# A change to a kernel

A Trainium2 kernel in raw Bass. Each change is traced through the code before it is run; then its result is given, and at the end why.

## The inputs

From the reference program:

~~~python
D_MODEL = 1024
BATCH = 1
SEQ = 1024
DEPTH = 1
DEC_BATCH = 8
DEC_SEQ = 16
PAST_LEN = 512
CHUNK = 64
N_META = 16
EPS = 1e-6
POOL_GROUPS = 4
POOL_WINDOWS = (2, 4, 8, 16)
POOL_GROUP_DIM = D_MODEL // POOL_GROUPS
POOL_WIDTH = POOL_GROUPS * POOL_GROUP_DIM
POOL_STATE = max(POOL_WINDOWS) - 1
N_HEADS = 8
N_KV_HEADS = 2
HEAD_DIM = D_MODEL // N_HEADS
KV_REP = N_HEADS // N_KV_HEADS
Q_WIDTH = N_HEADS * HEAD_DIM
KV_WIDTH = N_KV_HEADS * HEAD_DIM
N_IDX_HEADS = 4
IDX_DIM = 64
IDX_TOPK = 256
IDX_W_SCALE = (N_IDX_HEADS * IDX_DIM) ** -0.5
ATTN_SCALE = HEAD_DIM ** -0.5
QUERY_BLOCK = 128
ROPE_THETA = 500000.0
ROT_FRACTION = 4
IN_WIDTHS = (POOL_WIDTH, Q_WIDTH, KV_WIDTH, KV_WIDTH, N_IDX_HEADS * IDX_DIM, IDX_DIM, N_IDX_HEADS, D_MODEL, D_MODEL)
SPLIT_POINTS = tuple(int(s) for s in np.cumsum(IN_WIDTHS)[:-1])
IN_WIDTH = sum(IN_WIDTHS)
N_EXPERT_GROUPS = 4
EXPERTS_PER_GROUP = 8
N_EXPERTS = N_EXPERT_GROUPS * EXPERTS_PER_GROUP
EXPERT_TOPK = 2
def setup_inputs(seed: int = 0) -> dict:
    key = jax.random.key(seed)
    ks = jax.random.split(key, 22)
    def nrm(k, shape, scale=1.0):
        return jax.random.normal(k, shape, jnp.float32) * scale
    return {
        'x_prompt': nrm(ks[0], (BATCH, SEQ, D_MODEL)),
        'x_sample': nrm(ks[1], (DEC_BATCH, DEC_SEQ, D_MODEL)),
        'cache_k': nrm(ks[2], (DEPTH, DEC_BATCH, N_META + PAST_LEN, N_KV_HEADS, HEAD_DIM)),
        'cache_v': nrm(ks[3], (DEPTH, DEC_BATCH, N_META + PAST_LEN, N_KV_HEADS, HEAD_DIM)),
        'cache_idx_k': nrm(ks[4], (DEPTH, DEC_BATCH, N_META + PAST_LEN, IDX_DIM)),
        'state_pool': nrm(ks[5], (DEPTH, DEC_BATCH, POOL_STATE, POOL_WIDTH)),
        'meta_tokens': nrm(ks[6], (N_META, D_MODEL)),
        'norm_mix_g': 1.0 + nrm(ks[7], (DEPTH, D_MODEL), 0.01),
        'norm_ffn_g': 1.0 + nrm(ks[8], (DEPTH, D_MODEL), 0.01),
        'norm_final_g': 1.0 + nrm(ks[9], (D_MODEL,), 0.01),
        'w_in': nrm(ks[10], (DEPTH, D_MODEL, IN_WIDTH), D_MODEL ** -0.5),
        'w_pool': nrm(ks[11], (DEPTH, POOL_GROUPS, POOL_GROUP_DIM, POOL_GROUP_DIM), POOL_GROUP_DIM ** -0.5),
        'pool_scale': 1.0 + nrm(ks[12], (DEPTH, POOL_WIDTH), 0.01),
        'w_attn_out': nrm(ks[13], (DEPTH, Q_WIDTH, D_MODEL), Q_WIDTH ** -0.5),
        'w_out': nrm(ks[14], (DEPTH, D_MODEL, D_MODEL), D_MODEL ** -0.5),
        'w_router_group': nrm(ks[15], (DEPTH, D_MODEL, N_EXPERT_GROUPS), D_MODEL ** -0.5),
        'b_router_group': nrm(ks[16], (DEPTH, N_EXPERT_GROUPS), 0.01),
        'w_router_expert': nrm(ks[17], (DEPTH, D_MODEL, N_EXPERTS), D_MODEL ** -0.5),
        'b_router_expert': nrm(ks[18], (DEPTH, N_EXPERTS), 0.01),
        'w_expert_gate': nrm(ks[19], (DEPTH, N_EXPERTS, D_MODEL, D_EXPERT), D_MODEL ** -0.5),
        'w_expert_up': nrm(ks[20], (DEPTH, N_EXPERTS, D_MODEL, D_EXPERT), D_MODEL ** -0.5),
        'w_expert_down': nrm(ks[21], (DEPTH, N_EXPERTS, D_EXPERT, D_MODEL), D_EXPERT ** -0.5),
    }
def setup_inputs(seed=0):
    import zlib
    import numpy as np
    out = dict(_drawn_inputs(seed))
    spreads = {}
    factors = {}
    for name, (base, spread) in spreads.items():
        noise = np.random.default_rng([zlib.crc32(name.encode()), seed]).standard_normal(out[name].shape)
        drawn = base * np.exp(spread * noise) if base else spread * noise
        out[name] = jnp.asarray(drawn.astype(out[name].dtype))
    for name, factor in factors.items():
        out[name] = (out[name] * factor).astype(out[name].dtype)
    return out
~~~

## The kernel

This version passes the check below. Parts that the changes do not touch are left out, as marked.

~~~python
import math
from contextlib import ExitStack
import numpy as np
import concourse.bass as bass
from concourse import mybir
F32 = mybir.dt.float32
F32R = mybir.dt.float32r
BF16 = mybir.dt.bfloat16
I32 = mybir.dt.int32
U32 = mybir.dt.uint32
ALU = mybir.AluOpType
ACT = mybir.ActivationFunctionType
AX = mybir.AxisListType
P = 128
D = 1024
KD = D // P
# ... lines 17 to 22 left out
NT = NPT + 1
COLS = META + SEQ + DEC_B * DEC_S
TOK = COLS - META
# ... lines 26 to 35 left out
POOL_STATE = 15
C_Z, C_Q, C_KV, C_IDX, C_GA, C_GB = 0, 1024, 2048, 2560, 2884, 3908
# ... lines 38 to 43 stand in the diff
MASKED = -3.0e38
TAKEN = -3.4e38
# ... lines 46 to 56 left out
def build(nc, a):
    ctx = ExitStack()
    with ctx:
        def sb(name, shape, dt=F32):
            return ctx.enter_context(nc.sbuf_tensor(name, shape, dt))
        def sem(name):
            return ctx.enter_context(nc.semaphore(name))
        def sems(name, n):
            return [sem(f"{name}{i}") for i in range(n)]
# ... lines 66 to 125 left out
        with ExitStack() as index_stage:
            index_stage.enter_context(nc.sbuf_tensor("h_and_high_first", [P, 2 * KD * COLS + 2 * KD * 256], F32))
            idx_stage = index_stage.enter_context(nc.sbuf_tensor("index_stage", [P, 4, 1, IDXW], F32))
        with ExitStack() as slots_h:
            for q in range(1, 3):
                e_rest[q] = slots_h.enter_context(nc.sbuf_tensor(f"expert_rest{q}", [P, 2, KD, P], F32R))
                slots_h.enter_context(nc.sbuf_tensor(f"down_of_slot{q}", [P, D], F32))
            rowsT_lo = slots_h.enter_context(nc.sbuf_tensor("rowsT_lo", [P, 2, KD, P], F32R))
        RH = sb("region_h", [P, 9344])
        with ExitStack() as out_weights_lo:
            w_out_lo = out_weights_lo.enter_context(nc.sbuf_tensor("w_out_lo", [P, KD, D], F32R))
        e_high = [None] * 2
        with ExitStack() as expert_parts:
            expert_parts.enter_context(nc.sbuf_tensor("gathered_first", [P, 3072], F32))
# ... lines 140 to 145 stand in the diff
        with ExitStack() as merged:
            merged.enter_context(nc.sbuf_tensor("slot_first", [P, 4096], F32))
            m_hi = [merged.enter_context(nc.sbuf_tensor(f"merged_hi{q}", [P, KD, P], F32R)) for q in range(2)]
            m_lo = [merged.enter_context(nc.sbuf_tensor(f"merged_lo{q}", [P, KD, P], F32R)) for q in range(2)]
        with ExitStack() as slots_w:
            for q in (0, 3):
                e_rest[q] = slots_w.enter_context(nc.sbuf_tensor(f"expert_rest{q}", [P, 2, KD, P], F32R))
                slots_w.enter_context(nc.sbuf_tensor(f"down_of_slot{q}", [P, D], F32))
            e_high[0] = slots_w.enter_context(nc.sbuf_tensor("expert_high0", [P, 2, KD, P], F32R))
        with ExitStack() as first_group:
# ... lines 156 to 161 left out
        RW = sb("region_w", [P, 8192])
        def view(r, off, *dims):
            n = int(np.prod(dims))
            v = r[:, off:off + n]
            if len(dims) == 2:
                v = v.rearrange("p (a b) -> p a b", a=dims[0])
            if len(dims) == 3:
                v = v.rearrange("p (a b c) -> p a b c", a=dims[0], b=dims[1])
            return v
        sm_at = [0]
        def sm(*dims):
            off = sm_at[0]
            sm_at[0] += int(np.prod(dims))
            assert sm_at[0] <= 510
            return view(small, off, *dims)
# ... lines 177 to 180 left out
        iota4 = consts[:, K_I4:K_I4 + NG]
        siota = consts[:, K_SI:K_SI + 1]
        overthr = consts[:, K_THR:K_THR + OVER_J]
        repb = cbf[:, 0:8 * P].rearrange("p (b m) -> p b m", b=8)
        upper = cbf[:, 8 * P:9 * P]
# ... lines 186 to 192 stand in the diff
        mx1 = sm(8)
        nmx = sm(8)
        rsum = sm(8)
        rinv = sm(8)
        m8 = sm(2, 8)
        tnrm = sm(NT + 1, 2)
        fnrm = sm(NT, 2)
        mhalf = sm(1)
        vjunk = sm(1)
        eps_col = sm(1)
        froot = sm(NT + 1, 1)
        pjunk = sm(3)
# ... lines 205 to 258 left out
        PB = [view(RT, 1520, REP, 1040), view(RT, 5680, REP, 1040)]
        PB_FIRST = [RW[:, 4096 + 1040 * r:4096 + 1040 * (r + 1)] for r in range(3)] + [RW[:, 0:1040]]
        PT = view(RT, 9840, 3, 512)
# ... lines 262 to 267 left out
        wao_raw = [RK[:, 7168 - 3072 * q:7168 - 3072 * q + D].rearrange("p (k n) -> p k n", k=KD) for q in range(3)]
        mT = view(RH, 0, NT, KD, P)
        wout = view(RT, 0, KD, D)
        sB = view(RT, 8192, 2, TOK)
# ... lines 272 to 279 stand in the diff
        NSLOT = len(eslot)
        def e_gate(s):
# ... lines 282 to 286 left out
        hg = view(RT, 0, 3, D)
        hgT = view(RT, 3072, 2, KD, P)
        silu = view(RT, 5120, 2, P)
        actT = view(RT, 5376, 2, P)
        act_rows = view(RT, 10752, 2, P)
        ysb = view(RT, 5632, 3, D)
        y2 = [view(RW, 2048 * i, 2, D) for i in range(4)] + [view(RT, 8704, 2, D)] + [view(RQ, 2048 * i, 2, D) for i in range(4)]
# ... lines 294 to 304 left out
        r_lg = rtile(40)
# ... lines 306 to 320 left out
        r_rb = rtile(NE)
# ... lines 322 to 330 left out
        onehots = rtile(NT + 1, NE, dt=BF16)
        a_bf = rtile(NT, NE, dt=BF16)
# ... lines 333 to 338 left out
        bank = [ctx.enter_context(nc.psum_tensor(f"bank{i}", [P, 512], F32)) for i in range(8)]
        uA_d = nc.dram_tensor("gated_pool_scratch", (KD, P, TOK), F32, kind="Internal").ap()
        sB_d = nc.dram_tensor("gate_b_scratch", (KD, P, TOK), F32, kind="Internal").ap()
        h2_d = nc.dram_tensor("ffn_input_scratch", (TOK, D), F32, kind="Internal").ap()
# ... lines 343 to 461 left out
        x_in = sems("token_rows_in", NX)
        g1_in = sem("gmix_in")
        const_in = sem("const_in")
        late_in = sem("late_const_in")
# ... lines 466 to 468 left out
        stage_in = sems("w_stage_in", 4)
        idx_in = sems("index_weights_or_rows_in", 4)
# ... lines 471 to 481 left out
        wao_in = sems("w_attn_out_in", 3)
        wao_high = sem("late_w_high")
        wao_low = sem("late_w_rest")
        wp_in = sems("w_pool_in", 2)
# ... lines 486 to 491 left out
        nat_out = sems("nat_out", 6)
# ... lines 493 to 501 left out
        st_in = sems("pool_state_in", 2)
        win_done = sem("windows_done")
        pool_out = sems("pool_rows_out", 2)
        u_done = sem("gated_pool_done")
        u_out = sems("gated_pool_out", 2)
        sb_out = sems("gate_b_out", 2)
        kb_in = sems("cache_in", 3)
# ... lines 509 to 522 left out
        mu_in = sems("gated_pool_in", 2)
        sbi_in = sems("gate_b_in", 2)
# ... lines 525 to 529 left out
        m_high = sem("merged_high")
        m_low = sem("merged_rest")
        o7_done = sem("out_proj_done")
# ... lines 533 to 542 stand in the diff
        eexp_in = sem("expert_exp_wanted")
        eexp_done = sem("expert_exp_done")
# ... lines 545 to 556 left out
        ew_in = sems("expert_weights_in", NSLOT)
        hg_in = sems("rows_gathered", 3)
# ... lines 559 to 569 left out
        y_out = sems("y_out", 3)
# ... lines 571 to 588 left out
        def _(sp):
# ... lines 590 to 656 left out
            def load_x2(t):
                sp.dma_start(x2[:, t, :], a["xa"][META + P * t:META + P * (t + 1), :]).then_inc(tile_in[t], 16)
# ... lines 659 to 686 left out
            sp.dma_start(gffn, a["gffn"]).then_inc(g2_in, 16)
# ... lines 688 to 698 left out
            for t in range(NT - 1):
                if t in (3, 6):
# ... lines 701 to 708 stand in the diff
            sp.wait_ge(hg_in[0], 16)
            for e in range(5, NSLOT):
# ... lines 711 to 727 left out
            for t in range(NT):
                sp.wait_ge(fin_ready, t + 1)
                dst = a["o_y"][t * P:(t + 1) * P, :] if t < NPT else a["o_ys"]
                sp.dma_start(dst, x2[:, t, :]).then_inc(fin_out, 16)
# ... lines 732 to 738 left out
        def _(pe):
# ... lines 740 to 847 left out
            pe.wait_ge(ix_low, len(LOW_AT))
            pe.wait_ge(kic_in, 16)
# ... lines 850 to 856 stand in the diff
                pe.wait_ge(wp_in[g % 2], 16 * (g // 2 + 1))
                for cc in range(2):
# ... lines 859 to 878 left out
            def qk(x, r, m):
# ... lines 880 to 903 left out
                else:
# ... lines 905 to 908 left out
                    mm(b[:, 0:c1 - c0], repb[:, i, :], sbias[:, c0:c1], start=True, stop=False,
                       skip_group_check=True)
# ... lines 911 to 924 left out
            def p_values(x, j):
# ... lines 926 to 932 left out
                if j == nb - 1:
                    mm(out[:, :].rearrange("p (r t) -> p r t", r=REP)[:, :, CHUNK:P], values, PTC,
                       start=False, stop=True, skip_group_check=True).then_inc(a_o, 1)
# ... lines 936 to 949 left out
            def s_values(x):
# ... lines 951 to 955 left out
                for gg in range(KVH):
                    for j in range(5):
                        src = PT[:, t % 3, j * P:(j + 1) * P] if j < 4 else PT[:, (t + 1) % 3, 0:P]
                        last = mm(ob[:, 64 * gg:64 * gg + 64], v[:, j, gg * HD:(gg + 1) * HD],
                                  src[:, 64 * gg:64 * gg + 64], start=(j == 0), stop=(j == 4),
                                  skip_group_check=True)
# ... lines 962 to 1006 left out
            def out_half(t, hf, k0, k1):
                u = 2 * t + hf
                bk, cs = bank[4 + hf][:, :], slice(hf * 512, (hf + 1) * 512)
                hi, lo = m_hi[t % 2], m_lo[t % 2]
                if k0 == 0 and u >= 2:
                    pe.wait_ge(x2_ready, u - 1)
                for k in range(k0, k1):
                    mm(bk, hi[:, k, :], w_out_hi[:, k, cs], start=(k == 0), stop=False, skip_group_check=True)
                    mm(bk, hi[:, k, :], w_out_lo[:, k, cs], start=False, stop=False, skip_group_check=True)
                    last = mm(bk, lo[:, k, :], w_out_hi[:, k, cs], start=False, stop=(k == KD - 1), skip_group_check=True)
                if k1 == KD:
                    last.then_inc(o7_done, 1)
            def out_half_first(hf):
                bk, cs = bank[4 + hf][:, :], slice(hf * 512, (hf + 1) * 512)
                for k in range(KD):
                    pe.wait_ge(wao_high, KD * (1 + hf) + k + 1)
                    mm(bk, m_hi[0][:, k, :], w_out_hi[:, k, cs], start=(k == 0), stop=False, skip_group_check=True)
                pe.wait_ge(m_low, 1)
                for k in range(KD):
                    mm(bk, m_lo[0][:, k, :], w_out_hi[:, k, cs], start=False, stop=False, skip_group_check=True)
                for k in range(KD):
                    pe.wait_ge(wao_low, KD * (1 + hf) + k + 1)
                    last = mm(bk, m_hi[0][:, k, :], w_out_lo[:, k, cs], start=False, stop=(k == KD - 1), skip_group_check=True)
                last.then_inc(o7_done, 1)
            def x2_trans(t, hf):
# ... lines 1032 to 1054 stand in the diff
                for q in range(2):
                    last = mm(bank[2][:, 0:2 * NE], r_at_place[:, q, :], r_entry[:, t % 2, q, :], start=(t == 0 and q == 0),
                              stop=(t == NT - 1 and q == 1), skip_group_check=True)
# ... lines 1058 to 1063 left out
            for t in range(1, NT):
                pe.wait_ge(m_high, t + 1)
                pe.wait_ge(m_low, t + 1)
                if t >= 3:
# ... lines 1068 to 1081 stand in the diff
                out_half(t, 1, k1, KD)
            x2_trans(NT - 1, 1)
# ... lines 1084 to 1088 left out
            mm(bank[1][:, P:P + NE], onesb, onehots[:, NT, :], start=True, stop=True).then_inc(rank_done, 1)
# ... lines 1090 to 1113 left out
            def gate_up_split(e):
# ... lines 1115 to 1126 left out
                for k in range(KD):
                    last = mm(out, rowsT_lo[:, par, k, :], high[:, :, k, :], start=False, stop=(k == KD - 1),
                              skip_group_check=True)
# ... lines 1130 to 1166 left out
            for t in range(1, NT, 2):
                pe.wait_ge(tile_in[t], tile_seen[t] + 32)
                for hf in range(2):
# ... lines 1170 to 1172 left out
                    mm(b, ident, x2[:, t, cs], start=False, stop=True).then_inc(y1_pe, 1)
        @block.scalar
        def _(act):
            cp = nc.scalar.copy
            act.dma_start(consts[:, :], a["consts"][:, 0:K_END]).then_inc(const_in, 16)
            act.dma_start(gmix, a["gmix"]).then_inc(g1_in, 16)
            def square1(tt):
# ... lines 1180 to 1183 left out
                nc.scalar.activation(sqj[0:rows, :], xin[tt % NX][0:rows, :], ACT.Square, scale=1.0 / 32.0,
                                     accum_out=tnrm[0:rows, tt, 0:1]).then_inc(ms1_ready, 1)
# ... lines 1186 to 1191 left out
            def split_hi(n, m0=0, m1=None):
# ... lines 1193 to 1196 left out
                for m in range(m0, W_STEPS[n] if m1 is None else m1):
                    s = W_AT[n] + m
                    act.wait_ge(*staged(s))
                    cp(w_hi(n)[:, kk * m:kk * (m + 1), :], stage(s if s < KD else s % 4, kk, wd)).then_inc(w_hi_done, 1)
            def evac_nat(key):
# ... lines 1202 to 1205 left out
                if kind == "v":
                    cp(vS[:, tt, :], bk[:, 0:256]).then_inc(pj_evac, 1)
                    return
                nbuf_free(RI[key])
                cp(nbuf[0:rows, RI[key] % 6, :], bk[0:rows, 0:256]).then_inc(pj_evac, 1)
# ... lines 1211 to 1322 left out
            for n, (kind, b, _, _) in enumerate(PIECES):
# ... lines 1324 to 1326 left out
                for cc in range(2):
# ... lines 1328 to 1338 left out
                    for j, (c0, c1) in enumerate(COL3 if kind == "z" else TOK3):
                        u = U[kind, b, (cc, j)]
                        act.wait_ge(pj_done, u + 1)
                        if kind == "z":
                            cp(zT[:, cc, c0:c1], bank[u % 4][:, 0:c1 - c0]).then_inc(pj_evac, 1)
# ... lines 1344 to 1360 left out
            def tevac(x, j):
# ... lines 1362 to 1364 left out
                if kind == "p" and j == trs_of(x) - 1:
                    late = bank[3 + t % 2][0:CHUNK, :].rearrange("p (r t) -> p r t", r=REP)[:, :, CHUNK:P]
                    cp(PTC[0:CHUNK, :, :], late).then_inc(a_te, 1)
                elif kind == "p":
                    rows = key_tile(x, j)[1]
                    cp(PT[0:rows, t % 3, :], bank[3 + t % 2][0:rows, :]).then_inc(a_te, 1)
                elif j == 0:
                    cp(PT[:, t % 3, :], bank[3 + t % 2][:, :]).then_inc(a_te, 1)
                else:
                    cp(PT[0:32, t % 3, 0:P], bank[3 + t % 2][0:32, 0:P]).then_inc(a_te, 1)
            def wao_upper(c):
# ... lines 1376 to 1378 left out
                cp(wao_hi[c % 3][:, :, :], wao_raw[c % 3]).then_inc(wao_high, 1)
            def q_upper(x):
# ... lines 1381 to 1383 left out
                cp(qh[:, :, :], qT[:, hs, ts_]).then_inc(qk_high, 1)
            def first_group_steps(i):
                if i == 29:
# ... lines 1387 to 1390 left out
                    for m, (c0, c1) in enumerate(KEY_CHUNKS):
                        cp(k_hi_first[m][:, :], kT[:, 0, c0:c1]).then_inc(qk_high, 1)
                if i in (33, 34, 36, 37):
                    expo(PG[0], (33, 34, 36, 37).index(i))
                if i == 36:
                    act.wait_ge(pj_done, NU)
                    for c0, c1 in KEY_CHUNKS:
                        cp(k_hi[:, 1, c0:c1], kT[:, 1, c0:c1]).then_inc(qk_high, 1)
# ... lines 1399 to 1403 left out
            for st in STEPS[1:]:
# ... lines 1405 to 1408 left out
                for j in range(nb):
# ... lines 1410 to 1412 left out
                    if st == 0 and j == 3:
                        for m, (c0, c1) in enumerate(KEY_CHUNKS):
                            cp(k_hi[:, 0, c0:c1], k_hi_first[m][:, :]).then_inc(qk_high, 1)
# ... lines 1416 to 1426 left out
                    expo(S_STEP[st], 0)
            for c in range(1, KD):
# ... lines 1429 to 1443 stand in the diff
                act.wait_ge(eexp_in, t + 1)
                nc.scalar.activation(r_ex, r_dv, ACT.Exp).then_inc(eexp_done, 1)
            def merged_upper(t):
                if t >= 2:
                    act.wait_ge(o7_done, 2 * t - 2)
                cp(m_hi[t % 2][:, :, :], mT[:, t, :, :]).then_inc(m_high, 1)
            def wout_upper(hf):
                for k in range(KD):
                    cp(w_out_hi[:, k, hf * 512:(hf + 1) * 512], wout[:, k, hf * 512:(hf + 1) * 512]).then_inc(wao_high, 1)
# ... lines 1453 to 1462 left out
            for t in range(1, NT + 1):
# ... lines 1464 to 1477 left out
                else:
                    act.wait_ge(rstd_ready, NT)
                    act.wait_ge(h2_scaled, 1)
                    nc.scalar.activation(h2_last, h2_last, ACT.Copy, scale=tnrm[:, NT - 1, 1:2]).then_inc(h2_ready, 1)
                    act.wait_ge(h2_ready, NT)
                    act.dma_start(h2_d[(NT - 1) * P:NT * P, :], h2_last).then_inc(h2_last_out, 16)
# ... lines 1484 to 1486 left out
            def expert_upper(e):
# ... lines 1488 to 1490 left out
                cp(e_high[e % 2][:, 0, :, :], e_gate(e % NSLOT)).then_inc(wao_high, 1)
                cp(e_high[e % 2][:, 1, :, :], e_up(e % NSLOT)).then_inc(wao_high, 1)
            def rows_upper(e):
                for hf in range(2):
# ... lines 1495 to 1497 left out
                    cp(rowsT_hi[:, e % 2, 4 * hf:4 * hf + 4, :],
                       bank[4 + hf][:, :].rearrange("p (k t) -> p k t", k=4)).then_inc(te_evac, 1)
            def second_half(y):
                act.wait_ge(dn_done, y + 1)
                if y >= 3:
                    act.wait_ge(y_out[y % 3], 16 * (y // 3))
# ... lines 1504 to 1511 stand in the diff
            for e in range(NE):
                act.wait_ge(gu_done, e + 1)
# ... lines 1514 to 1523 left out
                cp(actT[:, e % 2, :], bank[6 + e % 2][:, 2 * P:3 * P]).then_inc(actT_ready, 1)
# ... lines 1525 to 1539 left out
            for t in range(NT):
# ... lines 1541 to 1546 left out
                else:
                    for hf in (1, 0):
                        act.wait_ge(y1_pe, t + 1 - hf)
                        nc.scalar.activation(fsq[:, t % 2, hf * 512:(hf + 1) * 512], bank[t - 1 + hf][:, :], ACT.Square,
                                             scale=1.0 / 32.0, accum_out=fnrm[:, t, hf:hf + 1]).then_inc(fms_ready, 1)
# ... lines 1552 to 1560 left out
        def _(dve):
            tt = nc.vector.tensor_tensor
            ts = nc.vector.tensor_scalar
            stt = nc.vector.scalar_tensor_tensor
            dve_n = [0]
            def link(ins):
                dve_n[0] += 1
                ins.then_inc(dve_c, 1)
                dve.wait_ge(dve_c, dve_n[0])
            def h_rows(tt):
# ... lines 1571 to 1573 left out
                stt(out=x, in0=x, scalar=tnrm[0:rows, tt, 1:2], in1=gmix[0:rows, :],
                    op0=ALU.mult, op1=ALU.mult).then_inc(hn_ready, 1)
            def h_rest(tt):
                c0, rows = tcols(tt)
                for hf in range(2):
                    dve.wait_ge(h_high, 2 * tt + hf + 1)
                    nc.vector.tensor_tensor(h_lo[:, 4 * hf:4 * hf + 4, c0:c0 + rows],
                        bank[6 + hf][:, :].rearrange("p (k t) -> p k t", k=4)[:, :, 0:rows],
                        h_hi[:, 4 * hf:4 * hf + 4, c0:c0 + rows].bitcast(F32), ALU.subtract).then_inc(h_ready, 1)
            def split_lo(n, m0, m1):
                wd = PIECES[n][3]
                kk = KD // W_STEPS[n]
                for m in range(m0, m1):
                    s = W_AT[n] + m
                    dve.wait_ge(w_hi_done, s + 1)
                    tt(w_lo(n)[:, kk * m:kk * (m + 1), :], stage(s if s < KD else s % 4, kk, wd),
                       w_hi(n)[:, kk * m:kk * (m + 1), :].bitcast(F32), ALU.subtract).then_inc(w_lo_done, 1)
            def index_rest(tt_):
                for key in IDX_KEYS[tt_]:
# ... lines 1593 to 1595 left out
                    if key[0] == "ki":
                        tt(ki_lo[:, c0:c0 + rows], bk[:, 0:rows], ki_hi[:, c0:c0 + rows].bitcast(F32),
                           ALU.subtract).then_inc(ix_low, 1)
# ... lines 1599 to 1629 left out
            for s, (i, (c0, c1), h) in enumerate(SCU):
# ... lines 1631 to 1633 left out
                if h == 0:
                    ts(dst, rel[:, s % NREL, 0:c1 - c0], w, None, ALU.mult).then_inc(sc_acc, 1)
                else:
                    dve.wait_ge(sc_acc, s)
                    stt(out=dst, in0=rel[:, s % NREL, 0:c1 - c0], scalar=w, in1=dst,
                        op0=ALU.mult, op1=ALU.add).then_inc(sc_acc, 1)
# ... lines 1640 to 1654 left out
            def bias_of(i):
                if i == 8:
                    ts(sbias[:, :], sc_s[:, 0:SK], BETWEEN, NEG_BIAS, ALU.is_gt, ALU.mult).then_inc(selected, 1)
# ... lines 1658 to 1671 left out
            def ttr(x, r):
# ... lines 1673 to 1677 left out
                for m, (c0, c1) in enumerate(ch):
                    n = S_AT[x] + r * len(ch) + m
                    dve.wait_ge(a_s, n + 1)
                    add = sc[i][:, c0:c1] if kind == "p" else zero[:, 0:c1 - c0]
                    nc.vector.tensor_tensor_reduce(out=probs_of(x, r)[:, c0:c1], in0=logits_bank(x, n)[:, 0:c1 - c0], in1=add,
                                                   scale=1.0, scalar=MASKED, op0=ALU.add, op1=ALU.max,
# ... lines 1684 to 1690 left out
                ts(stat(x, r, "neg"), src, -ATTN_SCALE, None, ALU.mult).then_inc(a_max, 1)
            def scale(x, r):
# ... lines 1693 to 1695 left out
                ts(p, p, stat(x, r, "inv"), None, ALU.mult).then_inc(a_p, 1)
            def oevac(x):
# ... lines 1698 to 1709 left out
                tt(lo, src, hi.bitcast(F32), ALU.subtract).then_inc(a_oe, 1)
# ... lines 1711 to 1713 left out
            def q_rest(x):
                qh, (hs, ts_), n = q_at(x)
                dve.wait_ge(qk_high, high_at(n))
                tt(o_hi[:, hs, ts_], qT[:, hs, ts_], qh[:, :, :].bitcast(F32), ALU.subtract).then_inc(qk_low, 1)
            q_rest(PG[0])
            for m, (c0, c1) in enumerate(KEY_CHUNKS):
                dve.wait_ge(qk_high, m + 2)
                tt(k_lo[:, 0, c0:c1], kT[:, 0, c0:c1], k_hi_first[m][:, :].bitcast(F32), ALU.subtract).then_inc(qk_low, 1)
# ... lines 1722 to 1749 left out
            for c in range(KD):
                dve.wait_ge(sbi_in[c % 2], 16 * (c // 2 + 1))
                dve.wait_ge(mu_in[c % 2], 16 * (c // 2 + 1))
                for j, (c0, c1) in enumerate(TOK3):
# ... lines 1754 to 1757 left out
                    tt(mtmp[:, u % 2, :], bank[u % 4][:, 0:384], sB[:, c % 2, c0:c1], ALU.mult).then_inc(b6_evac, 1)
                    dve.wait_ge(b6_evac, u + 1)
                    part = mT[:, c0 // P:c1 // P, c, :]
                    tt(part, part, mtmp[:, u % 2, :].rearrange("p (t x) -> p t x", x=P), ALU.add).then_inc(m_ready, 1)
            def resid(t, hf):
                dve.wait_ge(tile_in[t], tile_seen[t] + 16)
# ... lines 1764 to 1780 stand in the diff
                link(nc.vector.tensor_copy(r_gsel, r_i8g[:, 0:1]))
                link(ts(r_mk, iota4, r_gsel, None, ALU.is_equal))
                link(ts(r_mk2, r_mk, 1.0, 3.0e38, ALU.subtract, ALU.mult))
                link(tt(r_em, r_lg[:, 8:8 + NE].rearrange("p (a b) -> p a b", a=NG),
                        r_mk2.unsqueeze(2).to_broadcast([P, NG, EPG]), ALU.add))
                link(nc.vector.max(r_m8e, r_emf))
                link(nc.vector.max_index(r_i8e, r_m8e, r_emf))
                tt(r_dv, r_m8e[:, 1:2], r_m8e[:, 0:1], ALU.subtract).then_inc(eexp_in, 1)
# ... lines 1789 to 1791 left out
                link(tt(a_bf[:, t, :], r_oh[:, t, 0:NE], r_oh[:, t, NE:2 * NE], ALU.add))
                tt(onehots[:, t + 1, :], onehots[:, t, :], a_bf[:, t, :], ALU.add).then_inc(hot_ready, 1)
                dve.wait_ge(gexp_done, t + 1)
                dve.wait_ge(eexp_done, t + 1)
                link(ts(r_den, r_ex, 1.0, r_gs, ALU.add, ALU.mult))
                link(nc.vector.reciprocal(pairs[:, t, 0, 1:2], r_den))
                link(tt(pairs[:, t, 1, 1:2], pairs[:, t, 0, 1:2], r_ex, ALU.mult))
                if t >= 2:
                    dve.wait_ge(listed, t - 1)
                for q in range(2):
                    tt(r_entry[:, t % 2, q, :].rearrange("p (e w) -> p e w", w=2),
                       r_oh[:, t, q * NE:(q + 1) * NE].unsqueeze(2).to_broadcast([P, NE, 2]),
# ... lines 1804 to 1810 stand in the diff
                                                        accum_out=r_rank[:, t, q:q + 1]))
                if t >= 1:
# ... lines 1813 to 1817 left out
                link(stt(out=r_pos, in0=r_rank[:, t, :], scalar=float(NE), in1=r_if[:, t, :], op0=ALU.mult, op1=ALU.add))
# ... lines 1819 to 1822 left out
            def merged_rest(t):
# ... lines 1824 to 1826 left out
                tt(m_lo[t % 2][:, :, :], mT[:, t, :, :], m_hi[t % 2][:, :, :].bitcast(F32),
                   ALU.subtract).then_inc(m_low, 1)
            merged_rest(0)
            for hf in range(2):
                for k in range(KD):
# ... lines 1832 to 1853 stand in the diff
            found = bank[2][:, 0:2 * NE].rearrange("p (e w) -> p e w", w=2)
            link(ts(heads[:, :, 0], found[:, :, 0], float(SENT), None, ALU.add))
            ts(gidx, heads[:, :, 0], 1, None, ALU.logical_shift_right).then_inc(gidx_ready, 1)
            nc.vector.tensor_copy(pos_w[:, :, 1], found[:, :, 1])
# ... lines 1858 to 1865 stand in the diff
                link(nc.vector.tensor_tensor_scan(f_cum, f_one, f_flag.rearrange("p a b -> p (a b)"), 0.0, ALU.mult, ALU.add))
                link(ts(f_junk, f_cum, siota, 0.0, ALU.is_le, ALU.add, accum_out=f_id))
                link(nc.vector.tensor_copy(over_i[:, 0:1], f_id))
                nc.vector.tensor_copy(over_i[:, 1:2], f_cum[:, NE * OVER_J - 1:NE * OVER_J]).then_inc(over_ready, 1)
            def act_of(par):
                tt(actT[:, par, :], silu[:, par, :], bank[6 + par][:, P:2 * P], ALU.mult).then_inc(act_ready, 1)
            def expert_lower(e):
                for h, raw in ((0, e_gate(e % NSLOT)), (1, e_up(e % NSLOT))):
                    dve.wait_ge(wao_high, 3 * KD + 2 * e + h + 1)
                    tt(e_rest[e % NSLOT][:, h, :, :], raw, e_high[e % 2][:, h, :, :].bitcast(F32),
                       ALU.subtract).then_inc(wao_low, 1)
            def rows_lower(e):
                for hf in range(2):
                    dve.wait_ge(te_evac, 2 * e + hf + 1)
                    ks = slice(4 * hf, 4 * hf + 4)
                    tt(rowsT_lo[:, e % 2, ks, :], bank[4 + hf][:, :].rearrange("p (k t) -> p k t", k=4),
                       rowsT_hi[:, e % 2, ks, :].bitcast(F32), ALU.subtract).then_inc(rows_low, 1)
            def first_half(y):
# ... lines 1884 to 1886 left out
                ts(ysb[:, y % 3, 0:512], bank[2 * (y % 2)][:, :], pos_w[:, y, 1:2], None, ALU.mult).then_inc(y_ready, 1)
# ... lines 1888 to 1891 left out
            for e in range(NE):
# ... lines 1893 to 1895 left out
                tt(act_rows[:, e % 2, :], silu[:, e % 2, :], bank[6 + e % 2][:, P:2 * P], ALU.mult).then_inc(act_ready, 1)
# ... lines 1897 to 1907 left out
            with dve.If(n_over > 0):
                with dve.Fori(0, n_over) as it:
# ... lines 1910 to 1915 left out
                    ts(ysb[:, 0, 512:1024], bank[1][:, :], pos_w_o[:, 1:2], None, ALU.mult).then_inc(y_ready, 1)
            dve.wait_ge(gfin_in, 16)
            def combine(t):
                dve.wait_ge(tile_in[t], tile_seen[t] + 32)
                link(tt(x2[:, t, :], y2[t][:, 0, :], x2[:, t, :], ALU.add))
                tt(x2[:, t, :], y2[t][:, 1, :], x2[:, t, :], ALU.add).then_inc(y1_done, 1)
            def final(t):
                dve.wait_ge(frstd_ready, t + 1)
                link(nc.vector.reciprocal(froot[:, t, :], froot[:, t, :]))
                if t % 2 == 0:
                    stt(out=x2[:, t, :], in0=x2[:, t, :], scalar=froot[:, t, :], in1=gfin,
                        op0=ALU.mult, op1=ALU.mult).then_inc(fin_ready, 1)
# ... lines 1928 to 1942 left out
        def _(pool):
            tt = nc.gpsimd.tensor_tensor
            pool_n = [0]
            def link(ins):
                pool_n[0] += 1
                ins.then_inc(pool_c, 1)
                pool.wait_ge(pool_c, pool_n[0])
            link(nc.gpsimd.memset(mhalf, -0.5))
            link(nc.gpsimd.memset(eps_col, EPS))
            def split_lo(n):
                wd = PIECES[n][3]
                kk = KD // W_STEPS[n]
                for m in range(W_STEPS[n]):
                    s = W_AT[n] + m
                    pool.wait_ge(w_hi_done, s + 1)
                    tt(w_lo(n)[:, kk * m:kk * (m + 1), :], stage(s if s < KD else s % 4, kk, wd),
                       w_hi(n)[:, kk * m:kk * (m + 1), :].bitcast(F32), ALU.subtract).then_inc(w_lo_done, 1)
# ... lines 1960 to 1999 left out
            def rstd1(t):
                pool.wait_ge(ms1_ready, t + 1)
                rstd(tnrm, t, tcols(t)[1]).then_inc(rstd1_ready, 1)
# ... lines 2003 to 2005 left out
            for i in range(11):
                if i + 2 < 10:
                    rstd1(i + 2)
                if i == 2:
                    pool.dma_start(kiC[:, :, 0:CACHE], a["kiC"].rearrange("q p s -> p q s")).then_inc(kic_in, 16)
                    pool.dma_start(cbf_raw[:, :], a["cbf"]).then_inc(late_in, 16)
                    pool.dma_start(wrout, a["wrout"].rearrange("(k p) e -> p k e", p=P)).then_inc(late_in, 16)
                if i == 3:
# ... lines 2014 to 2026 stand in the diff
            pool.dma_start(list_d.rearrange("(p n) w -> p (n w)", p=P), empty_i).then_inc(list_init, 16)
            pool.wait_ge(list_init, 16)
# ... lines 2029 to 2038 left out
            def windows(g, cc):
# ... lines 2040 to 2059 left out
                tt(dst_s, cur_s[:, :, 15:31], z_s[:, :, 15:31], ALU.subtract).then_inc(win_done, 1)
# ... lines 2061 to 2065 left out
            def gate_mult(g):
                for cc in range(2):
# ... lines 2068 to 2070 left out
                    tt(u, u, sg[:, cc, :], ALU.mult).then_inc(u_done, 1)
# ... lines 2072 to 2107 left out
            for m, (c0, c1) in enumerate(KEY_CHUNKS):
                pool.wait_ge(qk_high, 3 + m + 2)
                tt(k_lo[:, 1, c0:c1], kT[:, 1, c0:c1], k_hi[:, 1, c0:c1].bitcast(F32), ALU.subtract).then_inc(k_low1, 1)
# ... lines 2111 to 2114 left out
            for c in range(KD):
                pool.wait_ge(wao_high, c + 1)
                tt(wao_lo[c % 3][:, :, :], wao_raw[c % 3], wao_hi[c % 3][:, :, :].bitcast(F32), ALU.subtract).then_inc(wao_low, 1)
# ... lines 2118 to 2123 left out
            for t in range(NT):
# ... lines 2125 to 2128 left out
                if t == NT - 1:
                    pool.wait_ge(x2_ready, 2 * NT)
                    tt(h2_last, x2[:, t, :], gffn, ALU.mult).then_inc(h2_scaled, 1)
                pool.wait_ge(ms_ready, t + 1)
                rstd(tnrm, t).then_inc(rstd_ready, 1)
            list_out(NT - 2)
            def gather(dst, idx, s):
                pool.indirect_dma_start(out=dst, out_offset=None, in_=h2_d,
                                        in_offset=bass.IndirectOffsetOnAxis(ap=idx, axis=0),
                                        bounds_check=TOK - 1, oob_is_err=False).then_inc(s, 16)
            def scatter(src, idx, s):
# ... lines 2140 to 2147 stand in the diff
                gather(hg[:, e, :], gidx[:, e:e + 1], hg_in[e])
            list_out(NT - 1)
# ... lines 2150 to 2161 left out
            with pool.If(n_over > 0):
                pool.wait_ge(dn_done, NE)
                with pool.Fori(0, n_over) as it:
# ... lines 2165 to 2173 left out
                    tt(pjunk[:, 0:1], mhalf, mhalf, ALU.add).then_inc(ov_c, 1)
                    gather(hg[:, 0, :], gidx_o[:, 0:1], ov_h)
                    pool.wait_ge(y_ready, NE + 1 + it)
                    tt(pjunk[:, 1:2], mhalf, mhalf, ALU.add).then_inc(ov_c, 1)
# ... lines 2178 to 2261 left out
~~~

## The check

Each version is built for the chip and then run in the instruction-level simulator with its race detector on. The run must end, and the outputs must be finite and agree with the reference within bounds. A version can fail by a data race, a semaphore race, a deadlock, NaN or inf, wrong values, a read of memory that it has not written, or a refusal by the build. The simulator fills memory that was never written with NaN and refuses most reads of bytes that still belong to an earlier tile.

## Change 1, to the kernel above

~~~diff
--- before.py
+++ after.py
@@ -38,6 +38,7 @@
 IDXW = IH * ID + ID + IH
 NE, DE = 32, 128
 NG, EPG = 4, 8
+RC = 8 + NE
 MAX_OVER = 2 * TOK // P
 OVER_J = TOK // P - 1
 SENT = 4096
@@ -140,6 +141,12 @@
             rowsT_hi = expert_parts.enter_context(nc.sbuf_tensor("rowsT_hi", [P, 2, KD, P], F32R))
             expert_parts.enter_context(nc.sbuf_tensor("act_and_rows_first", [P, 3584], F32))
             e_high[1] = expert_parts.enter_context(nc.sbuf_tensor("expert_high1", [P, 2, KD, P], F32R))
+        with ExitStack() as router_parts:
+            router_parts.enter_context(nc.sbuf_tensor("w_out_first", [P, 8192], F32))
+            x2T_lo = router_parts.enter_context(nc.sbuf_tensor("x2T_lo", [P, KD, P], F32R))
+            wr_parts = router_parts.enter_context(nc.sbuf_tensor("router_weight_parts", [P, KD, 2 * RC], F32R))
+            router_parts.enter_context(nc.sbuf_tensor("gap_of_parts", [P, 1024 - 16 * RC], F32))
+            x2T_hi = router_parts.enter_context(nc.sbuf_tensor("x2T_hi", [P, KD, P], F32R))
         RT = sb("region_t", [P, 11392])
         with ExitStack() as heads_lo_p:
             o_lo_p = heads_lo_p.enter_context(nc.sbuf_tensor("o_lo_prompt", [P, HEADS, SEQ], F32R))
@@ -186,7 +193,7 @@
         onesb = cbf[:, 9 * P:10 * P]
         pscale = sm(KD)
         wis = sm(10, IH)
-        rbias = sm(NG + NE)
+        rbias = sm(RC)
         wrout = sm(KD, NG + NE)
         gffnT = sm(KD)
         mx3 = sm(8, 3)
@@ -272,8 +279,7 @@
         mtmp = view(RT, 10496, 2, 384)
         x2 = view(RK, 0, NT, D)
         gffn = RK[:, 9216:10240]
-        h2 = view(RT, 8192, 2, D)
-        x2T = view(RT, 10240, KD, P)
+        h2 = RW[:, 3072:4096]
         rt = RS
         eslot = ([RW[:, 0:3072]] + [RH[:, 3072 * i:3072 * i + 3072] for i in range(2)] + [RW[:, 3072:6144]]
                  + [RQ[:, 3072 * i:3072 * i + 3072] for i in range(3)])
@@ -533,10 +539,12 @@
         x2_ready = sem("x2_ready")
         ms_ready = sem("mean_square_ready")
         h2_ready = sem("h2_ready")
-        h2_out = sems("h2_out", 2)
+        h2_out = sem("h2_out")
         h2_last_out = sem("last_h2_out")
         t7_done = sem("x2_transposed")
         t7_evac = sem("x2_transposed_evacuated")
+        t7_low = sem("x2_transposed_rest")
+        wr_split = sem("router_weights_split")
         lg_done = sem("router_logits_done")
         gexp_in = sem("group_exp_wanted")
         gexp_done = sem("group_exp_done")
@@ -701,8 +709,9 @@
                     sp.wait_ge(m_low, t)
                     load_e(t // 3)
                 sp.wait_ge(h2_ready, t + 1)
-                sp.dma_start(h2_d[t * P:(t + 1) * P, :], h2[:, t % 2, :]).then_inc(h2_out[t % 2], 16)
+                sp.dma_start(h2_d[t * P:(t + 1) * P, :], h2).then_inc(h2_out, 16)
             sp.wait_ge(o7_done, 2 * NT)
+            sp.wait_ge(h2_out, 16 * (NT - 1))
             load_e(3)
             sp.wait_ge(h2_last_out, 16)
             load_e(4)
@@ -850,7 +859,7 @@
             for tt in range(V_HEAD, 10):
                 proj_nat(("v", 0, tt))
                 scores(SC_PER_V * (tt - V_HEAD), SC_PER_V * (tt - V_HEAD + 1))
-            pe.wait_ge(late_in, 96)
+            pe.wait_ge(late_in, 112)
             nat_run([("k", 0, tt) for tt in TILES["k"]])
             def pool_prod(g):
                 pe.wait_ge(win_done, 2 * g + 2)
@@ -1032,23 +1041,32 @@
                 u = 2 * t + hf
                 pe.wait_ge(x2_ready, u + 1)
                 if u >= 2:
-                    pe.wait_ge(t7_evac, u - 1)
+                    pe.wait_ge(t7_low, u - 1)
                 for j in range(4):
                     k = 4 * hf + j
                     last = nc.tensor.transpose(bank[6 + hf][:, j * P:(j + 1) * P], x2[:, t, k * P:(k + 1) * P], ident)
                 last.then_inc(t7_done, 1)
             def logits(t):
-                pe.wait_ge(t7_evac, 2 * t + 2)
+                pe.wait_ge(t7_low, 2 * t + 1)
                 if t >= 2:
                     pe.wait_ge(pos_ready, t - 1)
+                if t == 0:
+                    pe.wait_ge(wr_split, 1)
                 for k in range(KD):
-                    last = mm(bank[t % 2][:, 0:NG + NE], x2T[:, k, :], wrout[:, k, :], start=(k == 0), stop=(k == KD - 1),
+                    if k == 4:
+                        pe.wait_ge(t7_evac, 2 * t + 2)
+                    mm(bank[t % 2][:, 0:2 * RC], x2T_hi[:, k, :], wr_parts[:, k, :], start=(k == 0), stop=False,
+                       skip_group_check=True)
+                for k in range(KD):
+                    if k == 4:
+                        pe.wait_ge(t7_low, 2 * t + 2)
+                    last = mm(bank[t % 2][:, 0:RC], x2T_lo[:, k, :], wr_parts[:, k, 0:RC], start=False, stop=(k == KD - 1),
                               skip_group_check=True)
                 last.then_inc(lg_done, 1)
             def rank(t):
                 pe.wait_ge(hot_ready, t + 1)
-                mm(bank[t % 2][:, 64:64 + NE], upper, a_bf[:, t, :], start=True, stop=False, skip_group_check=True)
-                mm(bank[t % 2][:, 64:64 + NE], onesb, onehots[:, t, :], start=False, stop=True,
+                mm(bank[t % 2][:, 96:96 + NE], upper, a_bf[:, t, :], start=True, stop=False, skip_group_check=True)
+                mm(bank[t % 2][:, 96:96 + NE], onesb, onehots[:, t, :], start=False, stop=True,
                    skip_group_check=True).then_inc(rank_done, 1)
             def listing(t):
                 pe.wait_ge(list_ready, t + 1)
@@ -1068,14 +1086,14 @@
                     listing(t - 3)
                 out_half(t, 0, 0, KD)
                 x2_trans(t - 1, 1)
-                k1 = 4 if t < NT - 1 else 1
+                k1 = 4 if t < NT - 1 else 2
                 out_half(t, 1, 0, k1)
                 if t >= 2:
                     rank(t - 2)
                 logits(t - 1)
                 if t == NT - 1:
-                    out_half(t, 1, k1, 6)
-                    k1 = 6
+                    out_half(t, 1, k1, 7)
+                    k1 = 7
                     rank(t - 1)
                     listing(t - 2)
                 x2_trans(t, 0)
@@ -1429,15 +1447,15 @@
                 wao_upper(c)
             def norm2(t):
                 act.wait_ge(x2_ready, 2 * t + 2)
-                if t >= 2:
-                    act.wait_ge(h2_out[t % 2], 16 * (t // 2))
-                nc.scalar.activation(h2[:, t % 2, :], x2[:, t, :], ACT.Square, scale=1.0 / 32.0,
+                if t >= 1:
+                    act.wait_ge(h2_out, 16 * t)
+                nc.scalar.activation(h2, x2[:, t, :], ACT.Square, scale=1.0 / 32.0,
                                      accum_out=tnrm[:, t, 0:1]).then_inc(ms_ready, 1)
             def x2t(t, hf):
                 act.wait_ge(t7_done, 2 * t + hf + 1)
                 if t >= 1:
                     act.wait_ge(lg_done, t)
-                cp(x2T[:, 4 * hf:4 * hf + 4, :], bank[6 + hf][:, :].rearrange("p (k t) -> p k t", k=4)).then_inc(t7_evac, 1)
+                cp(x2T_hi[:, 4 * hf:4 * hf + 4, :], bank[6 + hf][:, :].rearrange("p (k t) -> p k t", k=4)).then_inc(t7_evac, 1)
             def route_exp(t):
                 act.wait_ge(gexp_in, t + 1)
                 nc.scalar.activation(r_gexp, r_lg[:, 0:NG], ACT.Exp, bias=r_ngm, accum_out=r_gs).then_inc(gexp_done, 1)
@@ -1504,8 +1522,7 @@
                 nc.scalar.activation(ysb[:, y % 3, 512:1024], bank[2 * (y % 2) + 1][:, :], ACT.Copy,
                                      scale=pos_w[:, y, 1:2]).then_inc(y_act, 1)
             act.wait_ge(o7_done, 2 * NT)
-            for s in range(2):
-                act.wait_ge(h2_out[s], 16 * (NT // 2))
+            act.wait_ge(lg_done, NT)
             expert_upper(0)
             expert_upper(1)
             rows_upper(0)
@@ -1764,17 +1781,20 @@
                 dve.wait_ge(o7_done, 2 * t + hf + 1)
                 part = x2[:, t, hf * 512:(hf + 1) * 512]
                 tt(part, bank[4 + hf][:, :], part, ALU.add).then_inc(x2_ready, 1)
+            def x2t_rest(t, hf):
+                dve.wait_ge(t7_evac, 2 * t + hf + 1)
+                tt(x2T_lo[:, 4 * hf:4 * hf + 4, :], bank[6 + hf][:, :].rearrange("p (k t) -> p k t", k=4),
+                   x2T_hi[:, 4 * hf:4 * hf + 4, :].bitcast(F32), ALU.subtract).then_inc(t7_low, 1)
             def h2_of(t):
                 dve.wait_ge(rstd_ready, t + 1)
-                stt(out=h2[:, t % 2, :], in0=x2[:, t, :], scalar=tnrm[:, t, 1:2], in1=gffn,
+                stt(out=h2, in0=x2[:, t, :], scalar=tnrm[:, t, 1:2], in1=gffn,
                     op0=ALU.mult, op1=ALU.mult).then_inc(h2_ready, 1)
             def route(t):
                 lg, scale_x = bank[t % 2], tnrm[:, t, 1:2]
                 dve.wait_ge(lg_done, t + 1)
                 dve.wait_ge(rstd_ready, t + 1)
-                stt(out=r_lg[:, 0:NG], in0=lg[:, 0:NG], scalar=scale_x, in1=rbias[:, 0:NG], op0=ALU.mult, op1=ALU.add)
-                link(stt(out=r_lg[:, 8:8 + NE], in0=lg[:, NG:NG + NE], scalar=scale_x, in1=rbias[:, NG:NG + NE],
-                         op0=ALU.mult, op1=ALU.add))
+                link(stt(out=r_lg, in0=lg[:, 0:RC], scalar=scale_x, in1=rbias, op0=ALU.mult, op1=ALU.add))
+                link(stt(out=r_lg, in0=lg[:, RC:2 * RC], scalar=scale_x, in1=r_lg, op0=ALU.mult, op1=ALU.add))
                 link(nc.vector.max(r_m8g, r_lg[:, 0:8]))
                 ts(r_ngm, r_m8g[:, 0:1], -1.0, None, ALU.mult).then_inc(gexp_in, 1)
                 link(nc.vector.max_index(r_i8g, r_m8g, r_lg[:, 0:8]))
@@ -1804,7 +1824,7 @@
                        pairs[:, t, q, :].unsqueeze(1).to_broadcast([P, NE, 2]), ALU.mult)
             def place(t):
                 dve.wait_ge(rank_done, t + 1)
-                link(nc.vector.tensor_copy(r_rb, bank[t % 2][:, 64:64 + NE]))
+                link(nc.vector.tensor_copy(r_rb, bank[t % 2][:, 96:96 + NE]))
                 for q in range(2):
                     link(nc.vector.tensor_tensor_reduce(out=r_junk[:, q, :], in0=r_oh[:, t, q * NE:(q + 1) * NE],
                                                         in1=r_rb, scale=1.0, scalar=0.0, op0=ALU.mult, op1=ALU.add,
@@ -1832,22 +1852,37 @@
                     part = slice(hf * 512, (hf + 1) * 512)
                     dve.wait_ge(wao_high, KD * (1 + hf) + k + 1)
                     tt(w_out_lo[:, k, part], wout[:, k, part], w_out_hi[:, k, part].bitcast(F32), ALU.subtract).then_inc(wao_low, 1)
-            link(nc.vector.memset(r_lg[:, 4:8], MASKED))
+            dve.wait_ge(late_in, 112)
+            nc.vector.memset(rbias[:, NG:8], MASKED)
+            for o in (0, RC):
+                nc.vector.memset(wr_parts[:, :, o + NG:o + 8].bitcast(F32), 0.0)
+            link(nc.vector.tensor_copy(wr_parts[:, :, 0:NG], wrout[:, :, 0:NG]))
+            link(nc.vector.tensor_copy(wr_parts[:, :, 8:RC], wrout[:, :, NG:NG + NE]))
+            tt(wr_parts[:, :, RC:RC + NG], wrout[:, :, 0:NG], wr_parts[:, :, 0:NG].bitcast(F32), ALU.subtract)
+            tt(wr_parts[:, :, RC + 8:2 * RC], wrout[:, :, NG:NG + NE], wr_parts[:, :, 8:RC].bitcast(F32),
+               ALU.subtract).then_inc(wr_split, 1)
             link(nc.vector.memset(onehots[:, 0, :], 0.0))
             merged_rest(1)
             for t in range(NT):
                 resid(t, 0)
+                if t >= 1:
+                    x2t_rest(t - 1, 1)
                 if t >= 2:
                     place(t - 2)
                 if t >= 1:
                     route(t - 1)
                 if t == NT - 1:
                     place(t - 1)
+                if 1 <= t < NT - 1:
+                    x2t_rest(t, 0)
                 resid(t, 1)
+                if t == 0 or t == NT - 1:
+                    x2t_rest(t, 0)
                 if t < NT - 1:
                     if t + 2 < NT:
                         merged_rest(t + 2)
                     h2_of(t)
+            x2t_rest(NT - 1, 1)
             route(NT - 1)
             place(NT - 1)
             dve.wait_ge(listed, NT)
@@ -1858,8 +1893,6 @@
             def overflow_table():
                 dve.wait_ge(rank_done, NT + 1)
                 link(nc.vector.memset(f_one, 1.0))
-                overflow_counts()
-            def overflow_counts():
                 link(nc.vector.tensor_copy(r_rb, bank[1][:, P:P + NE]))
                 link(tt(f_flag, r_rb.unsqueeze(1).to_broadcast([P, OVER_J, NE]),
                         overthr.unsqueeze(2).to_broadcast([P, OVER_J, NE]), ALU.is_gt))
@@ -2014,13 +2047,14 @@
                     pool.dma_start(pscale, a["pscale"]).then_inc(late_in, 16)
                     pool.dma_start(gffnT, a["gffnT"]).then_inc(late_in, 16)
                     pool.dma_start(entry[:, :], a["entry"]).then_inc(late_in, 16)
-                    pool.dma_start(rbias, a["rbias"]).then_inc(late_in, 16)
+                    pool.dma_start(rbias[:, 0:NG], a["rbias"][:, 0:NG]).then_inc(late_in, 16)
+                    pool.dma_start(rbias[:, 8:RC], a["rbias"][:, NG:NG + NE]).then_inc(late_in, 16)
                 if i >= 1:
                     for key in IDX_KEYS[i - 1]:
                         rope(key)
             nat_run([("k", 0, tt) for tt in TILES["k"]])
             pool.wait_ge(rope_done, N_K)
-            pool.wait_ge(late_in, 96)
+            pool.wait_ge(late_in, 112)
             link(tt(wrout, wrout, gffnT.unsqueeze(2).to_broadcast([P, KD, NG + NE]), ALU.mult))
             pool.wait_ge(sc_acc, len(SCU))
             link(nc.gpsimd.memset(empty_i, SENT))
@@ -2140,8 +2174,7 @@
                 pool.indirect_dma_start(out=y_d, out_offset=bass.IndirectOffsetOnAxis(ap=idx, axis=0), in_=src,
                                         in_offset=None, bounds_check=2 * TOK - 1, oob_is_err=False).then_inc(s, 16)
             pool.wait_ge(o7_done, 2 * NT)
-            for s in range(2):
-                pool.wait_ge(h2_out[s], 16 * (NT // 2))
+            pool.wait_ge(h2_out, 16 * (NT - 1))
             pool.wait_ge(h2_last_out, 16)
             pool.wait_ge(gidx_ready, 1)
             for e in range(3):
~~~

### Trace

1. Hunks in order.
 - `RC = 8 + NE` = 40.
 - `router_parts` overlays region_t: x2T_lo at 8192..9216, wr_parts (8·80 = 640) at 9216..9856, a gap of 1024-640 = 384, x2T_hi at 10240..11264.
 - `rbias` grows from 36 to 40 columns.
 - `h2` moves from two buffers in RT to one, `RW[:, 3072:4096]`; the old x2T view goes.
 - Semaphores: one `h2_out`, plus new `t7_low` and `wr_split`.
 - SP: store from the single h2, and a new wait before `load_e(3)`.
 - PE: late_in 112; transposes wait on t7_low; logits become three products in columns 0:80; rank moves to 96:128; k1 splits become 2 and 7.
 - ACT: norm2, x2t, and the wait before the experts.
 - DVE: x2t_rest, h2_of, route, place, the weight split, the loop order, the overflow helper merged.
 - Pool: two rbias DMAs, late_in 112, the h2_out wait.

2. Does late_in reach 112? The printed increments are cbf, wrout, pscale, gffnT, entry and two for rbias: seven, so 7·16 = 112. Every printed threshold is the full total.

3. Are the weights that DVE splits already scaled? Pool runs `link(tt(wrout, wrout, gffnT...))` before its gate_mult, which increments `u_done`. DVE waits on `mu_in` for the gated rows reloaded from scratch before it reaches the split. The store and reload lines between are left out, but the printed semaphore names follow that chain. PE reads wr_parts only after `wr_split`.

4. Padding: columns 4..7 of both halves of wr_parts are zeroed and `rbias[:, NG:8]` is MASKED. The first stt gives 0·scale + MASKED and the second adds 0, so r_lg 4..7 stays MASKED. r_lg is `rtile(40)`, which matches RC. The two rbias DMAs write 0:4 and 8:40, disjoint from the memset.

5. PSUM: logits use 320 bytes of bank t%2, with `start` only at k = 0, and accumulate the low part into 0:40. rank(t) starts in the same bank at 96:128 after `hot_ready` t+1, so route(t) has read its logits. logits(t) waits `pos_ready` t-1, which is place(t-2), the previous reader of that bank. For banks 6 and 7, ACT reads first, DVE reads after `t7_evac`, and the next transpose waits `t7_low` u-1. These accesses are in sequence.

6. Is there a cycle between PE and DVE? Trip t = 1: PE runs out_half(1,0), x2_trans(0,1), half of out_half(1,1), then logits(0) needing t7_low 2. DVE runs resid(1,0), then x2t_rest(0,1), which supplies that 2. PE then issues x2_trans(1,0), which needs t7_low 1 and x2_ready 3; DVE x2t_rest(1,0) waits t7_evac 3, and resid(1,1) waits o7_done 4, issued after that transpose. Trip t = 4 has the same form: logits(3) needs t7_low 8 from x2t_rest(3,1). Trip t = 8: DVE does place(6), route(7), place(7), resid(8,1), x2t_rest(8,0); PE does rank(7) after `out_half(t, 1, k1, 7)`, then x2_trans(8,0) with t7_low 15, then k = 7. No cycle among printed lines; ACT's order at 1464 to 1477 is left out.

7. x2T buffers: ACT overwrites x2T_hi for tile t after `lg_done` t. DVE overwrites x2T_lo only after that evacuation, hence also after lg_done t. The area is sB and mtmp before; DVE is their reader, has waited `b6_evac` for its reads of sB, where wr_parts lies, and writes wr_parts later. e_high[1] at 8704..10752 covers parts of x2T_lo, wr_parts and x2T_hi; ACT's new `act.wait_ge(lg_done, NT)` follows their last readers.

8. h2, trips 0, 4, 7. norm2(0) has no wait. norm2(4) waits `h2_out` 64, the stores of tiles 0 to 3; h2_of(4) writes after rstd_ready 5, SP stores after h2_ready 5. norm2(7) waits 112. The single buffer is rotated properly for tiles 0 to 7. m_hi and m_lo begin at RW 4096, and eslot[0] ends at 3072, so neither meets h2.

9. The last trip, t = 8. `norm2` writes its squares into `h2` for whatever tile it is given, and it is the only printed increment of `ms_ready`; Pool's `pool.wait_ge(ms_ready, t + 1)` runs to 9. So norm2(8) writes RW 3072..4096 as junk, after `x2_ready` 18 and `h2_out` 128. Tile 8's own rows go through h2_last, so no h2_out increment follows that write.

10. Who else writes there? eslot[3] is `RW[:, 3072:6144]`, the target of `load_e(3)`. SP waits `o7_done` 18 and `h2_out` 16·8 = 128, then loads. Could those waits cover norm2(8)? x2_ready 18 comes from resid(8,1), itself waiting o7_done 18, so the Square starts after the event that frees SP. h2_out 128 counts stores of tiles 0 to 7 only. `h2_last_out`, which does follow ms_ready 9 through rstd_ready, is waited after load_e(3). The ACT write and the DMA write of the same 4 KiB per partition are therefore unordered.

11. Was this present before? h2 was RT 8192..10240, untouched by any eslot; e_high[1] there is written by ACT after its wait on `rstd_ready` 9, which follows `ms_ready` 9. The move creates the conflict. The call of norm2(8) sits in left-out lines, and so does load_e's body; a separate scratch for the last square or a wait inside load_e would remove it, but nothing printed shows either.

12. Other removals: Pool's gather still waits for all eight stores (128) and the last one. ACT's dropped h2_out wait guarded RT bytes that h2 no longer uses. The overflow helper's merge keeps its body.

13. Weighing: counts, banks and the PE/DVE order hold. The one fault found is the last mean-square junk write into RW 3072..4096 against the DMA of expert slot 3, with no wait ordering them on any schedule. A happens-before detector should report it as a write-write race. The doubt is the unseen ACT loop.

Verdict before the run: it fails with a data race (chance of passing: 30 in 100).

### Result

The version failed with a data race.

~~~text
RaceCondition: Single-core race (core 0)
WRITE(region_w) without proper synchronization with prior op WRITE(region_w) that updates expert_weights_in3 to 16, but this WRITE only waited on expert_weights_in3 >= 0. The prior op is SDMA packets on HWDGE queue of SP (qSPDynamicHW) engines 0,1,2,3,4,5,6,7,8,9,10,11,12,13,14,15 (#205 on engine 0).
Prior Instruction I-402 :  SP DMACopy wait:S[h2_out]>=128 out=[dt.float32@region_w_set+3072:[[8192, 128], [1, 1024]]] in=[dt.float32@in_wg_set+393216:[[1024, 128], [1, 1024]]] queue=qSPDynamicHW mode=Copy oob_is_err=True cce_op=AluOpType.bypass single_packet=False ant_dge_precooked=True  update:S[expert_weights_in3]+=16
Current Instruction I-10980 : ACT Activation wait:S[h2_out]>=128 out=[dt.float32@region_w_set+3072:[[8192, 128], [1, 1024]], dt.float32@small_set+472:[[510, 128], [1, 1]]] in=[dt.float32@region_kv_set+8192:[[10240, 128], [1, 1024]], 0, 0.03125, 0] func=ActivationFunctionType.Square  update:S[mean_square_ready]++1
~~~

## Trying a fix

Step 10 found it: I-402 is `load_e(3)` writing RW from 3072 after `h2_out` 128, and I-10980 is `norm2(8)`'s Square into the same 1024 columns. SP needs a wait, here on `ms_ready` 9, the completion count of that last scratch write.

~~~diff
--- before.py
+++ after.py
@@ -713,4 +713,5 @@
             sp.wait_ge(o7_done, 2 * NT)
             sp.wait_ge(h2_out, 16 * (NT - 1))
+            sp.wait_ge(ms_ready, NT)
             load_e(3)
             sp.wait_ge(h2_last_out, 16)
~~~

The ninth increment of `ms_ready` is attached to the Square itself, so slot 3 is loaded only after the last write to `h2`. That Square needs `x2_ready` 18 and `h2_out` 128, neither of which needs slot 3, so no cycle is expected. The eight stores are still covered by the existing wait. What remains is a fault in the expert phase that this race hid, with `e_high[1]` over the router parts guarded by `lg_done` 9. Chance of passing: 85 in 100.

The patched version passed the check.

The patched version passed the check; it was not run on a chip. The new wait cures the fault: the ninth `ms_ready` increment marks the last square complete before SP loads slot 3. It gives up the overlap of that load with the square; `load_e(4)` already waited for `h2_last_out`. Moving that wait above `load_e(3)` would order the pair too, but later. The pass does not prove each hunk alone.

## Why change 1 failed

A DMA that refills a buffer must be ordered, directly or through a chain of waits, after the completion of the last write there, junk included. `h2_last_out` does follow the last square, through `rstd_ready`, but SP waits for it one load too late. Before the change `h2` lay in region_t, which no `eslot` touches.

By the code, a chip could be harmed: squares landing after the load would replace gate weights of expert 3. The Trainium skill's architecture overview says that unsynchronised access to one memory is a real hazard.

The trace in hindsight. The forecast was right. Steps 9 and 10 decided it, and they hold; the message names their pair.

Step 8 is wrong in one phrase: `norm2(0)` does wait, for `x2_ready` 2, and lacks only a wait on `h2_out`; its conclusion for tiles 0 to 7 is not affected.

Recounted: seven late_in increments make 112; wr_parts is 640 columns and the gap 384; h2_out reaches 128 from eight stores; `e_high[1]` starts at 8704.

Step 3 leaned on left-out lines between `u_done` and `mu_in`, step 6 on ACT's hidden order, and steps 9 and 10 on the hidden call of `norm2` and body of `load_e`. The message settles the last two; the patched version's pass bears out steps 3 and 6 for the simulator only.

To carry over. When a scratch buffer moves onto memory that a later load reuses, trace its last write, including junk outputs of accumulating instructions, and check that the load's waits follow that write and not only the last useful store.
